# Sync-engine tail of the MoE loop: ordering of the result-plane loads against the last expert visits

A Trainium2 kernel in raw Bass, reviewed for correctness before it was run.

## The reference

~~~python
import jax, jax.numpy as jnp
from jax import lax
import numpy as np
D_MODEL = 1024
BATCH = 1
SEQ = 512
DEPTH = 1
D_MIX = D_MODEL
GDN_HEADS = 4
GDN_DK = 128
GDN_DV = 128
GDN_QK = GDN_HEADS * GDN_DK
GDN_V = GDN_HEADS * GDN_DV
GDN_CONV = 4
GDN_CHUNK = 64
CF_CH = D_MIX - GDN_V
CF_KERNEL = 31
N_EXPERTS = 32
TOP_K = 4
D_FF = D_MODEL
SWIGLU_LIMIT = 7.0
SWIGLU_ALPHA = 1.702
MOE_BLOCK = 128
NORM_EPS = 1e-6
OFF_Q = 0
OFF_K = OFF_Q + GDN_QK
OFF_V = OFF_K + GDN_QK
OFF_Z = OFF_V + GDN_V
OFF_B = OFF_Z + GDN_V
OFF_A = OFF_B + GDN_HEADS
OFF_CF = OFF_A + GDN_HEADS
IN_COLS = OFF_CF + 2 * CF_CH
kernel_name = "hybrid_gdn_conformer_moe_block"
def _rmsnorm(x, w):
    xf = x.astype(jnp.float32)
    y = xf * lax.rsqrt(jnp.mean(xf * xf, axis=-1, keepdims=True) + NORM_EPS)
    return (y * w.astype(jnp.float32)).astype(x.dtype)
def _layernorm(x, w, b):
    xf = x.astype(jnp.float32)
    mu = jnp.mean(xf, axis=-1, keepdims=True)
    xc = xf - mu
    y = xc * lax.rsqrt(jnp.mean(xc * xc, axis=-1, keepdims=True) + NORM_EPS)
    return (y * w.astype(jnp.float32) + b.astype(jnp.float32)).astype(x.dtype)
def _gated_rmsnorm(o, w, z):
    of = o.astype(jnp.float32)
    y = of * lax.rsqrt(jnp.mean(of * of, axis=-1, keepdims=True) + NORM_EPS) * w.astype(jnp.float32)
    return (y * jax.nn.silu(z.astype(jnp.float32))).astype(z.dtype)
def _l2norm(t):
    return t * lax.rsqrt(jnp.sum(t * t, axis=-1, keepdims=True) + NORM_EPS)
def _causal_dwconv(x, w):
    width, ch = w.shape
    return lax.conv_general_dilated(
        x, w[:, None, :].astype(x.dtype), window_strides=(1,), padding=[(width - 1, 0)],
        dimension_numbers=("NWC", "WIO", "NWC"), feature_group_count=ch)
def _chunked_gated_delta_rule(q, k, v, g, beta):
    f32 = jnp.float32
    b, s, h, dk = q.shape
    dv = v.shape[-1]
    c = GDN_CHUNK
    n = s // c
    q = q.astype(f32) * (dk ** -0.5)
    k, v, g, beta = k.astype(f32), v.astype(f32), g.astype(f32), beta.astype(f32)
    def chunks(t):
        return t.reshape(b, n, c, h, -1).transpose(0, 3, 1, 2, 4)
    q, k, v = chunks(q), chunks(k), chunks(v)
    g = g.reshape(b, n, c, h).transpose(0, 3, 1, 2)
    beta = beta.reshape(b, n, c, h).transpose(0, 3, 1, 2)
    g = jnp.cumsum(g, axis=-1)
    causal = jnp.tril(jnp.ones((c, c), dtype=bool))
    strict = jnp.tril(jnp.ones((c, c), dtype=bool), k=-1)
    diff = g[..., :, None] - g[..., None, :]
    decay = jnp.exp(jnp.where(causal, diff, -jnp.inf))
    kb = k * beta[..., None]
    vb = v * beta[..., None]
    a_strict = jnp.where(strict, jnp.einsum("bhncd,bhnmd->bhncm", kb, k) * decay, 0.0)
    lower = jnp.eye(c, dtype=f32) + a_strict
    rhs = jnp.concatenate([vb, kb * jnp.exp(g)[..., None]], axis=-1)
    sol = lax.linalg.triangular_solve(lower, rhs, left_side=True, lower=True, unit_diagonal=True)
    u_val = sol[..., :dv]
    w_key = sol[..., dv:]
    intra = jnp.einsum("bhncd,bhnmd->bhncm", q, k) * decay
    q_dec = q * jnp.exp(g)[..., None]
    k_tail = k * jnp.exp(g[..., -1:] - g)[..., None]
    g_tot = jnp.exp(g[..., -1])
    xs = tuple(jnp.moveaxis(t, 2, 0) for t in (u_val, w_key, q_dec, k_tail, intra, g_tot))
    def step(state, inp):
        u_c, w_c, qd_c, kt_c, in_c, gt_c = inp
        v_new = u_c - jnp.einsum("bhcd,bhde->bhce", w_c, state)
        o_c = jnp.einsum("bhcd,bhde->bhce", qd_c, state) + jnp.einsum("bhcm,bhme->bhce", in_c, v_new)
        state = state * gt_c[..., None, None] + jnp.einsum("bhcd,bhce->bhde", kt_c, v_new)
        return state, o_c
    state0 = jnp.zeros((b, h, dk, dv), f32)
    _, o = lax.scan(step, state0, xs)
    return o.transpose(1, 0, 3, 2, 4).reshape(b, s, h, dv)
def _moe(xn, w_router, b_router, w_gate_up, b_gate_up, w_down, b_down):
    b, s, d = xn.shape
    t = b * s
    xt = xn.reshape(t, d)
    logits = (xt @ w_router + b_router).astype(jnp.float32)
    top_val, top_idx = lax.top_k(logits, TOP_K)
    gates = jax.nn.softmax(top_val, axis=-1)
    p = t * TOP_K
    e_flat = top_idx.reshape(p).astype(jnp.int32)
    tok_flat = jnp.arange(p, dtype=jnp.int32) // TOP_K
    g_flat = gates.reshape(p)
    order = jnp.argsort(e_flat)
    e_s, tok_s, g_s = e_flat[order], tok_flat[order], g_flat[order]
    counts = jnp.bincount(e_s, length=N_EXPERTS).astype(jnp.int32)
    padded = ((counts + MOE_BLOCK - 1) // MOE_BLOCK) * MOE_BLOCK
    start = jnp.cumsum(counts) - counts
    pend = jnp.cumsum(padded)
    pstart = pend - padded
    dest = pstart[e_s] + (jnp.arange(p, dtype=jnp.int32) - start[e_s])
    n_blocks = -(-p // MOE_BLOCK) + N_EXPERTS
    rows = n_blocks * MOE_BLOCK
    row_tok = jnp.full((rows,), t, jnp.int32).at[dest].set(tok_s)
    row_gate = jnp.zeros((rows,), jnp.float32).at[dest].set(g_s)
    blk_start = jnp.arange(n_blocks, dtype=jnp.int32) * MOE_BLOCK
    blk_exp = jnp.minimum(jnp.searchsorted(pend, blk_start, side="right"), N_EXPERTS - 1)
    x_pad = jnp.concatenate([xt, jnp.zeros((1, d), xt.dtype)], axis=0)
    xb = x_pad[row_tok].reshape(n_blocks, MOE_BLOCK, d)
    def expert_block(args):
        x_blk, e = args
        hid = x_blk @ w_gate_up[e] + b_gate_up[e]
        gate, up = hid[:, :D_FF], hid[:, D_FF:]
        gate = jnp.minimum(gate, SWIGLU_LIMIT)
        up = jnp.clip(up, -SWIGLU_LIMIT, SWIGLU_LIMIT)
        glu = gate * jax.nn.sigmoid(SWIGLU_ALPHA * gate)
        return ((up + 1.0) * glu) @ w_down[e] + b_down[e]
    yb = lax.map(expert_block, (xb, blk_exp))
    weighted = yb.reshape(rows, d).astype(jnp.float32) * row_gate[:, None]
    y = jax.ops.segment_sum(weighted, row_tok, num_segments=t + 1)[:t]
    return y.astype(xn.dtype).reshape(b, s, d)
def setup_inputs(seed: int = 0) -> dict:
    key = jax.random.key(seed)
    ks = jax.random.split(key, 20)
    f32 = jnp.float32
    nrm = lambda k, shape, sc: jax.random.normal(k, shape, f32) * sc
    return {
        "x": jax.random.normal(ks[0], (BATCH, SEQ, D_MODEL), f32),
        "attn_norm_w": 1.0 + nrm(ks[1], (DEPTH, D_MODEL), 0.02),
        "w_in": nrm(ks[2], (DEPTH, D_MODEL, IN_COLS), D_MODEL ** -0.5),
        "gdn_conv_w": nrm(ks[3], (DEPTH, GDN_CONV, 2 * GDN_QK + GDN_V), GDN_CONV ** -0.5),
        "gdn_a_log": jnp.log(jax.random.uniform(ks[4], (DEPTH, GDN_HEADS), f32, 1.0, 16.0)),
        "gdn_dt_bias": nrm(ks[5], (DEPTH, GDN_HEADS), 0.1),
        "gdn_norm_w": 1.0 + nrm(ks[6], (DEPTH, GDN_DV), 0.02),
        "cf_dw_w": nrm(ks[7], (DEPTH, CF_KERNEL, CF_CH), CF_KERNEL ** -0.5),
        "cf_dw_b": nrm(ks[8], (DEPTH, CF_CH), 0.02),
        "cf_ln_w": 1.0 + nrm(ks[9], (DEPTH, CF_CH), 0.02),
        "cf_ln_b": nrm(ks[10], (DEPTH, CF_CH), 0.02),
        "w_out": nrm(ks[11], (DEPTH, D_MIX, D_MODEL), D_MIX ** -0.5),
        "ffn_norm_w": 1.0 + nrm(ks[12], (DEPTH, D_MODEL), 0.02),
        "w_router": nrm(ks[13], (DEPTH, D_MODEL, N_EXPERTS), D_MODEL ** -0.5),
        "b_router": nrm(ks[14], (DEPTH, N_EXPERTS), 0.01),
        "w_gate_up": nrm(ks[15], (DEPTH, N_EXPERTS, D_MODEL, 2 * D_FF), D_MODEL ** -0.5),
        "b_gate_up": nrm(ks[16], (DEPTH, N_EXPERTS, 2 * D_FF), 0.02),
        "w_down": nrm(ks[17], (DEPTH, N_EXPERTS, D_FF, D_MODEL), D_FF ** -0.5),
        "b_down": nrm(ks[18], (DEPTH, N_EXPERTS, D_MODEL), 0.02),
        "final_norm_w": 1.0 + nrm(ks[19], (D_MODEL,), 0.02),
    }
def reference(x, attn_norm_w, w_in, gdn_conv_w, gdn_a_log, gdn_dt_bias, gdn_norm_w,
              cf_dw_w, cf_dw_b, cf_ln_w, cf_ln_b, w_out, ffn_norm_w, w_router, b_router,
              w_gate_up, b_gate_up, w_down, b_down, final_norm_w):
    b, s, _ = x.shape
    for l in range(DEPTH):
        h = _rmsnorm(x, attn_norm_w[l])
        proj = h @ w_in[l]
        qkv = jax.nn.silu(_causal_dwconv(proj[..., OFF_Q:OFF_Z], gdn_conv_w[l]))
        q = _l2norm(qkv[..., :GDN_QK].astype(jnp.float32).reshape(b, s, GDN_HEADS, GDN_DK))
        k = _l2norm(qkv[..., GDN_QK:2 * GDN_QK].astype(jnp.float32).reshape(b, s, GDN_HEADS, GDN_DK))
        v = qkv[..., 2 * GDN_QK:].reshape(b, s, GDN_HEADS, GDN_DV)
        z = proj[..., OFF_Z:OFF_B].reshape(b, s, GDN_HEADS, GDN_DV)
        beta = jax.nn.sigmoid(proj[..., OFF_B:OFF_A].astype(jnp.float32))
        g = -jnp.exp(gdn_a_log[l].astype(jnp.float32)) * jax.nn.softplus(
            proj[..., OFF_A:OFF_CF].astype(jnp.float32) + gdn_dt_bias[l].astype(jnp.float32))
        o = _chunked_gated_delta_rule(q, k, v, g, beta)
        out_a = _gated_rmsnorm(o, gdn_norm_w[l], z).reshape(b, s, GDN_V)
        cf = proj[..., OFF_CF:]
        u = cf[..., :CF_CH] * jax.nn.sigmoid(cf[..., CF_CH:])
        u = _causal_dwconv(u, cf_dw_w[l]) + cf_dw_b[l]
        u = jax.nn.silu(_layernorm(u, cf_ln_w[l], cf_ln_b[l]))
        mix = jnp.concatenate([out_a.astype(x.dtype), u.astype(x.dtype)], axis=-1)
        x = x + mix @ w_out[l]
        x = x + _moe(_rmsnorm(x, ffn_norm_w[l]), w_router[l], b_router[l],
                     w_gate_up[l], b_gate_up[l], w_down[l], b_down[l])
    return _rmsnorm(x, final_norm_w)
_drawn_inputs = setup_inputs
def setup_inputs(seed=0):
    import zlib
    import numpy as np
    out = dict(_drawn_inputs(seed))
    spreads = {}
    factors = {'gdn_dt_bias': 4.383, 'b_gate_up': 5.714, 'b_down': 6.606, 'final_norm_w': 2.831}
    for name, (base, spread) in spreads.items():
        noise = np.random.default_rng([zlib.crc32(name.encode()), seed]).standard_normal(out[name].shape)
        drawn = base * np.exp(spread * noise) if base else spread * noise
        out[name] = __import__('jax').numpy.asarray(drawn.astype(out[name].dtype))
    for name, factor in factors.items():
        out[name] = (out[name] * factor).astype(out[name].dtype)
    return out
~~~

## The kernel before

This version passed the check below.

Parts that the change does not touch are left out, as marked.

~~~python
from contextlib import ExitStack
import concourse.bass as bass
from concourse import mybir
F32 = mybir.dt.float32
I32 = mybir.dt.int32
BF16 = mybir.dt.bfloat16
ALU = mybir.AluOpType
ACT = mybir.ActivationFunctionType
AX_X = mybir.AxisListType.X
P = 128
CHUNK = 64
TOP_K = 4
EPS = 1e-6
LIMIT = 7.0
ALPHA = 1.702
GROUP = 32
GROUPS = 4
CAP = GROUP * GROUPS
STAGES = 4
MID = 16
def block_kernel(nc, x, attn_norm_w, w_in, gdn_conv_w, gdn_a_log, gdn_dt_bias, gdn_norm_w, cf_dw_w, cf_dw_b,
                 cf_ln_w, cf_ln_b, w_out, ffn_norm_w, w_router, b_router, w_gate_up, b_gate_up, w_down,
                 b_down, final_norm_w, out):
    _, SEQ, D = x.shape
    H = gdn_a_log.shape[1]
    DK = gdn_norm_w.shape[1]
    QK = H * DK
    CF = cf_dw_w.shape[2]
    TAPS = cf_dw_w.shape[1]
    CONV = gdn_conv_w.shape[1]
    E = w_router.shape[2]
    T = SEQ // P
    KC = D // P
    CT = CF // P
    TH = T * H
    HALF = D // 2
    QD = D // 4
    PAD = TAPS - 1
    OFF_Z = 3 * QK
    OFF_BA = OFF_Z + QK
    OFF_CF = OFF_BA + 2 * H
    SLOT = 2 * D
    NR_ROWS = SEQ
    PAST = 4 * SEQ
    PADS = TOP_K * PAST
    ROUNDS_MAX = -(-SEQ // CAP)
# ... lines 47 to 51 left out
    with ExitStack() as ctx:
        def sb(name, cols, dt=F32):
            return ctx.enter_context(nc.sbuf_tensor(name, [P, cols], dt))
        def sem(name):
            return ctx.enter_context(nc.semaphore(name))
# ... lines 57 to 101 left out
        HS = T * CHUNK
# ... lines 103 to 127 left out
        LEVELS = [1, 2, 4, 8, 16, 32]
# ... lines 129 to 148 left out
        PT = take(CT, 52)
# ... lines 150 to 173 left out
        S = view(sqbuf, 0, H, P)
# ... lines 175 to 182 left out
        GT = vbuf[0:E, :]
# ... lines 184 to 189 left out
        sg = view(zrows, 0, GROUPS, KC * GROUP)
        u2 = view(zrows, CAP * 8, GROUPS, KC * GROUP)
        g2 = view(intra, 0, GROUPS, KC * GROUP)
        actT = view(intra, CAP * 8, GROUPS, KC * GROUP)
        yb = view(rows, 0, GROUPS, QD)
        y_end = view(wq, CAP * 16, GROUPS, QD)
        finw = rows[:, D:2 * D]
        fin = view(hbuf, 0, T, D)
        PLANES = [None, view(dslots, 0, T, D), view(ring, 4 * SLOT, T, D), view(ring, 6 * SLOT, T, D)]
        FIRST_PLANE = [view(convbuf, 0, 2, D), view(qkbuf, 0, 2, D)]
        xT_first = view(sqbuf, 0, GROUPS, KC * GROUP)
        EARLY = {4: rows[:, 0:SLOT], 5: wq[:, SLOT:2 * SLOT]}
        bank = [ctx.enter_context(nc.psum_tensor(f"bank{i}", [P, 512], F32)) for i in range(8)]
        xn_dram = nc.dram_tensor("xn_rows", [NR_ROWS, D], F32, kind="Internal").ap()
        y_dram = nc.dram_tensor("y_rows", [TOP_K * NR_ROWS, D], F32, kind="Internal").ap()
        xn_q = xn_dram.rearrange("r (j n) -> (r j) n", j=4)
        y_q = y_dram.rearrange("r (j n) -> (r j) n", j=4)
        x_in = [sem(f"x_in{t}") for t in range(T)]
        tile_in = [sem(f"tile_in{t}") for t in range(T)]
        slot_in = [sem(f"slot_in{i}") for i in range(12)]
        param_in, gate_in, bias_in, late_in, wr_in = (sem(n) for n in
                                                      ("param_in", "gate_in", "bias_in", "late_in", "wr_in"))
        early_in, first_in = sem("early_in"), sem("first_in")
        plane_in = [sem(f"plane_in{k}") for k in range(TOP_K - 1)]
        last_out, scattered_last = sem("last_out"), sem("scattered_last")
        added = sem("added")
        xn_out = [sem(f"xn_out{i}") for i in range(2)]
        act_self, dve_self, pool_self = sem("act_self"), sem("dve_self"), sem("pool_self")
        consts_ready, masks_ready = sem("consts_ready"), sem("masks_ready")
        params_turned, params_ready, bias_turned, bias_ready = (sem(n) for n in (
            "params_turned", "params_ready", "bias_turned", "bias_ready"))
        rstdx_ready, xs_ready, x_turned, h_act, h_dve = (sem(n) for n in (
            "rstdx_ready", "xs_ready", "x_turned", "h_act", "h_dve"))
        ab_done, ab_copied, ab_turned, g_ready, gsum_done, gc_ready = (sem(n) for n in (
            "ab_done", "ab_copied", "ab_turned", "g_ready", "gsum_done", "gc_ready"))
        cnt_read = sem("cnt_read")
        ab_dve, ab_act, ga_ready, fold_ready = sem("ab_dve"), sem("ab_act"), sem("ga_ready"), sem("fold_ready")
        proj_done, proj_act, proj_dve = (sem(n) for n in ("proj_done", "proj_act", "proj_dve"))
        conv_ready, tanh_ready, silu_ready, sq_ready = (sem(n) for n in (
            "conv_ready", "tanh_ready", "silu_ready", "sq_ready"))
        ssum_done, rs_ready, norm_ready = sem("ssum_done"), sem("rs_ready"), sem("norm_ready")
        gcb_done, kk_done, qk_done, kv_turned = (sem(n) for n in ("gcb_done", "kk_done", "qk_done", "kv_turned"))
        diff_ready, dec_ready, dmask_ready, egb_ready = (sem(n) for n in (
            "diff_ready", "dec_ready", "dmask_ready", "egb_ready"))
        a_ready, in_ready, kv_ready, qd_ready = (sem(n) for n in ("a_ready", "in_ready", "kv_ready", "qd_ready"))
        p_done, p_ready, xx_done, xx_ready = (sem(n) for n in ("p_done", "p_ready", "xx_done", "xx_ready"))
        uw_done, uw_ready = sem("uw_done"), sem("uw_ready")
        cacc_ready, mean_done, xc_ready, csq_ready, var_done, crs_ready, cy_ready, cth_ready, cmix_ready = (
            sem(n) for n in ("cacc_ready", "mean_done", "xc_ready", "csq_ready", "var_done", "crs_ready",
                             "cy_ready", "cth_ready", "cmix_ready"))
        ws_done, vn_ready, su_done, s_ready, o_done, o_copied = (sem(n) for n in (
            "ws_done", "vn_ready", "su_done", "s_ready", "o_done", "o_copied"))
        osq_ready, oss_ready, ors_ready, mix_ready, mix_turned, mixT_ready = (sem(n) for n in (
            "osq_ready", "oss_ready", "ors_ready", "mix_ready", "mix_turned", "mixT_ready"))
        op_done, x2_ready, rstd2_ready, xn_ready, xn_turned, xnT_ready = (sem(n) for n in (
            "op_done", "x2_ready", "rstd2_ready", "xn_ready", "xn_turned", "xnT_ready"))
        lgT_done, lgT_copied, lg_done, mx_ready, ex_ready, gate_ready = (sem(n) for n in (
            "lgT_done", "lgT_copied", "lg_done", "mx_ready", "ex_ready", "gate_ready"))
        pos_done, route_ready = sem("pos_done"), sem("route_ready")
        gm_ready, tg_ready, xnT_half = sem("gm_ready"), sem("tg_ready"), sem("xnT_half")
        gt_done, gt_copied, bd_done, acc_ready = (sem(n) for n in ("gt_done", "gt_copied", "bd_done", "acc_ready"))
        hot_ready, idx_done, idx_ready, gathered, xt_ready = (sem(n) for n in (
            "hot_ready", "idx_done", "idx_ready", "gathered", "xt_ready"))
        gu_used, hid_ready, g2_ready, sg_ready, act_ready = (sem(n) for n in (
            "gu_used", "hid_ready", "g2_ready", "sg_ready", "act_ready"))
        d_used, y_ready, scattered, y_last = sem("d_used"), sem("y_ready"), sem("scattered"), sem("y_last")
        d_last = sem("d_last")
        g2_last, sg_last, act_last = sem("g2_last"), sem("sg_last"), sem("act_last")
        fss_ready, fin_ready, pool_step, landed = (sem(n) for n in ("fss_ready", "fin_ready", "pool_step",
                                                                    "landed"))
        router_ready, rows_known = sem("router_ready"), sem("rows_known")
        norm_halved, csum_ready = sem("norm_halved"), sem("csum_ready")
        class Own:
            def __init__(self, eng, s):
                self.eng, self.s, self.n = eng, s, 0
            def mark(self, ins):
                ins.then_inc(self.s, 1)
                self.n += 1
            def settle(self):
                self.eng.wait_ge(self.s, self.n)
        TILES = [("cf", i // 2, i % 2) for i in range(2 * CT)]
        TILES += [("qkv", i // 3, i % 3) for i in range(3 * H)]
        TILES += [("z", t, 0) for t in range(T)]
        NT = len(TILES)
        Q0 = 2 * CT
        Z0 = Q0 + 3 * H
        CF_A, CF_B = OFF_CF, OFF_CF + CF
        UNITS = [CF_A, CF_B, CF_A + 256, CF_B + 256, 0, QK, 2 * QK, 256, QK + 256, 2 * QK + 256]
        UNIT_OF = {}
        for i in range(2 * CT):
            UNIT_OF[i] = (2 * (i // 4) + i % 2, (i // 2) % 2)
        for i in range(3 * H):
            UNIT_OF[Q0 + i] = (4 + 3 * (i // 6) + i % 3, (i // 3) % 2)
        NU = len(UNITS) + 2
        LAST_TILE = {}
        for i, (u, _) in UNIT_OF.items():
            LAST_TILE[u] = max(LAST_TILE.get(u, 0), i)
        LAST_TILE[NU - 2] = LAST_TILE[NU - 1] = NT - 1
        GDN_STEPS = 16
        XX_STEPS = 2 * len(LEVELS) - 1
        PER_SLOT = [5, 5, 6]
        def gdn_of(s):
            if s < Q0 + 4 or s >= Q0 + 4 + 3 * H:
                return None, []
            h, k = divmod(s - Q0 - 4, 3)
            a = sum(PER_SLOT[:k])
            return h, list(range(a, a + PER_SLOT[k]))
        def unit_ap(u):
            return view(ring, (u % 8) * SLOT, KC, 256) if u < NU - 2 else view(ring, (u % 8) * SLOT, 4, 512)
        def tokens_left(engine, i):
            return engine.value_load(left[0:1, bass.ds(i, 1)], min_val=0, max_val=SEQ)
        def visits_less_two(engine):
            return engine.value_load(n_iter[0:1, 0:1], min_val=E - 2, max_val=E * ROUNDS_MAX - 2)
        def bank_of(s):
            return bank[s % 3] if s < Z0 else bank[(s - Z0) % 2]
        MEAN_BANK = bank[2]
        MEAN_AT, VAR_AT = Z0, Z0 + 1
        PAIRS = [(bank[0], bank[1]), (bank[2], bank[7])]
        BIAS_PAIR = (bank[6], bank[7])
        block = ctx.enter_context(nc.Block())
        @block.sync
        def _(sp):
            sp.dma_start(xr[:, 0, :], x2d[0:P, :]).then_inc(x_in[0], 16)
            for i, v in enumerate((cf_dw_b, cf_ln_w, cf_ln_b)):
                sp.dma_start(prow[TAPS + i:TAPS + i + 1, :], v).then_inc(param_in, 16)
            sp.dma_start(prow[34:46, :], gdn_conv_w[0].rearrange("w (s c) -> (w s) c", s=3)).then_inc(param_in, 16)
            sp.dma_start(prow[46:48, :], attn_norm_w.rearrange("o (r c) -> (o r) c", r=2)).then_inc(param_in, 16)
            sp.dma_start(prow[48:50, :], ffn_norm_w.rearrange("o (r c) -> (o r) c", r=2)).then_inc(param_in, 16)
            for u in range(NU):
                if u >= 8:
                    sp.wait_ge(proj_done, LAST_TILE[u - 8] + 1)
                if u < NU - 2:
                    src = win[:, :, UNITS[u]:UNITS[u] + 256]
                else:
                    c = 4 * (u - NU + 2)
                    src = win[:, c:c + 4, OFF_Z:OFF_Z + QK]
                sp.dma_start(unit_ap(u), src).then_inc(slot_in[u % 8], 16)
            for i in range(4):
                sp.wait_ge(proj_done, LAST_TILE[4 + i] + 1)
                sp.dma_start(view(ring, (4 + i) * SLOT, 2, D), wout[:, 2 * i:2 * i + 2, :]).then_inc(
                    slot_in[4 + i], 16)
            def rows_of(e, c):
                return w_gate_up[0, e].rearrange("(p c) n -> p c n", c=KC)[:, c, :]
            def gate_up(i, c):
                src = w_gate_up[0, i % E].rearrange("(p c) n -> p c n", c=KC)[:, c:c + 2, :]
                sp.dma_start(view(ring, c * SLOT, 2, SLOT), src).then_inc(slot_in[c], 16)
            def down_rows(e, u, n=2):
                return w_down[0, e].rearrange("(p c) n -> p c n", c=KC)[:, 2 * u:2 * u + n, :]
            def down_pair(i, u):
                e = i % E if i is not None else E - 2
                sp.dma_start(view(dslots, u * SLOT, 4, D), down_rows(e, u, 4)).then_inc(slot_in[8 + u], 16)
            def down(i, u):
                e = i % E if i is not None else E - 2
                sp.dma_start(view(dslots, u * SLOT, 2, D), down_rows(e, u)).then_inc(slot_in[8 + u], 16)
            sp.wait_ge(proj_done, NT)
            for t in range(T):
                sp.dma_start(x2[:, t, :], x2d[t * P:(t + 1) * P, :]).then_inc(tile_in[t], 16)
            for c in (0, 2):
                gate_up(0, c)
            sp.wait_ge(cmix_ready, CT)
            down(0, 0)
            sp.wait_ge(su_done, 2 * T)
            for c in (4, 5):
                sp.dma_start(EARLY[c], rows_of(0, c)).then_inc(early_in, 16)
            sp.wait_ge(op_done, T)
            gate_up(0, 6)
            for i in range(2):
                sp.wait_ge(xn_out[i], 16 * T // 2)
            gate_up(1, 4)
            sp.wait_ge(first_in, 32)
            sp.wait_ge(gathered, 32)
            down(0, 1)
            down_pair(0, 2)
            sp.wait_ge(route_ready, 1)
            m = visits_less_two(sp)
            for c in (0, 2, 6):
                sp.wait_ge(gu_used, c + 2)
                gate_up(1, c)
            with sp.Fori(2, m + 1) as i:
                for c in range(0, KC, 2):
                    sp.wait_ge(gu_used, (i - 1) * KC + c + 2)
                    gate_up(i, c)
                for u in (0, 2):
                    sp.wait_ge(d_used, (i - 1) * 4 + u + 2)
                    down_pair(i - 1, u)
            def plane(k):
                return y_dram[k * NR_ROWS:(k + 1) * NR_ROWS, :].rearrange("(t p) d -> p t d", p=P)
            for c in range(0, KC, 2):
                if c == 4:
                    sp.wait_ge(landed, m * 16 + 16)
                    for half in range(2):
                        sp.dma_start(FIRST_PLANE[half], plane(0)[:, 2 * half:2 * half + 2, :]).then_inc(plane_in[0], 16)
                    for u in (0, 2):
                        sp.wait_ge(d_used, m * 4 + (u + 2))
                        down_pair(None, u)
                sp.wait_ge(gu_used, m * KC + (c + 2))
                gate_up(E - 1, c)
            for u in range(4):
                sp.wait_ge(gu_used, m * KC + (KC + u + 1))
                sp.dma_start(view(ring, u * SLOT, 2, D), down_rows(E - 1, u)).then_inc(slot_in[u], 16)
            sp.wait_ge(d_used, m * 4 + 8)
            sp.wait_ge(landed, m * 16 + 32)
            sp.dma_start(PLANES[1], plane(1)).then_inc(plane_in[1], 16)
            sp.wait_ge(gu_used, m * KC + 2 * KC)
            sp.wait_ge(scattered, m * (16 * GROUPS) + 16 * GROUPS)
            sp.dma_start(PLANES[2], plane(2)).then_inc(plane_in[2], 16)
            sp.wait_ge(scattered_last, 16 * GROUPS)
            for t in range(T):
                sp.dma_start(PLANES[3][:, t, :], plane(3)[:, t, :]).then_inc(tile_in[t], 16)
            for t in range(T):
                sp.wait_ge(fin_ready, t + 1)
                sp.dma_start(out2d[t * P:(t + 1) * P, :], fin[:, t, :]).then_inc(last_out, 16)
            sp.wait_ge(last_out, 16 * T)
        @block.gpsimd
        def _(pool):
            own = Own(pool, pool_self)
            def sel(v, pattern, base, ch, op=ALU.is_ge):
                own.mark(nc.gpsimd.affine_select(out=v, in_=v, compare_op=op, fill=0.0, base=base,
                                                 pattern=pattern, channel_multiplier=ch))
                own.settle()
            own.mark(nc.gpsimd.memset(consts[:, 0:14 * P], 1.0))
            own.mark(nc.gpsimd.memset(lmask1t, 1.0))
            for b in preb:
                own.mark(nc.gpsimd.memset(b[:, 0:CONV - 1], 0.0))
            own.mark(nc.gpsimd.memset(epst, EPS))
            own.mark(nc.gpsimd.memset(zero1, 0.0))
            own.mark(nc.gpsimd.memset(one1, 1.0))
            own.settle()
            nc.gpsimd.affine_select(out=ident, in_=ident, compare_op=ALU.is_equal, fill=0.0, base=0,
                                    pattern=[[-1, P]], channel_multiplier=1).then_inc(consts_ready, 1)
            pool.wait_ge(consts_ready, 1)
            two = lambda v: v.rearrange("p (i w) -> p i w", i=2)
            sel(triu, [[1, P]], 0, -1)
            sel(two(triu), [[-CHUNK, 2], [0, CHUNK]], 0, 1)
            sel(two(blk), [[-CHUNK, 2], [0, CHUNK]], 0, 1)
            sel(two(blk), [[CHUNK, 2], [0, CHUNK]], CHUNK - 1, -1)
            sel(half0, [[0, P]], CHUNK - 1, -1)
            sel(half1, [[0, P]], -CHUNK, 1)
            sel(strict, [[-1, P]], -1, 1)
            sel(two(strict), [[CHUNK, 2], [0, CHUNK]], CHUNK - 1, -1)
            sel(trif, [[1, P]], 0, -1)
            for s in LEVELS[1:]:
                n = P // (2 * s)
                v = lmask[s].rearrange("p (i w) -> p i w", i=n)
                sel(v, [[-2 * s, n], [0, 2 * s]], 0, 1)
                sel(v, [[2 * s, n], [0, 2 * s]], s - 1, -1)
                sel(v, [[0, n], [1, 2 * s]], -s, 0)
            v = lmask1t.rearrange("p (i w) -> p i w", w=2)
            sel(v, [[2, P // 2], [0, 2]], 1, -1)
            sel(v, [[-2, P // 2], [0, 2]], -1, 1)
            sel(v, [[0, P // 2], [-1, 2]], 0, 0)
            def chunks_only(out, full):
                own.mark(nc.gpsimd.tensor_tensor(out, full[:, 0:CHUNK], full[:, CHUNK:P], ALU.add))
            chunks_only(lmask1c, lmask1t)
            for s in LEVELS[1:]:
                chunks_only(lmaskc[s], lmask[s])
            chunks_only(strictc, strict)
            chunks_only(triuc, triu)
            chunks_only(identc, ident)
            own.mark(nc.gpsimd.iota(iota_e, pattern=[[1, E]], base=0, channel_multiplier=0,
                                    allow_small_or_imprecise_dtypes=True))
            own.mark(nc.gpsimd.iota(thr, pattern=[[CAP, ROUNDS_MAX - 1]], base=CAP, channel_multiplier=0,
                                    allow_small_or_imprecise_dtypes=True))
            own.mark(nc.gpsimd.iota(tokp, pattern=[[0, 1]], base=0, channel_multiplier=4,
                                    allow_small_or_imprecise_dtypes=True))
            own.mark(nc.gpsimd.iota(view(slot_no, 0, GROUPS, 4, GROUP),
                                    pattern=[[GROUP, GROUPS], [0, 4], [1, GROUP]], base=1, channel_multiplier=0,
                                    allow_small_or_imprecise_dtypes=True))
            for j in range(4):
                a = GROUP * j
                own.settle()
                own.mark(nc.gpsimd.memset(past[a:a + GROUP, :], float(PADS + j)))
            own.settle()
            nc.gpsimd.memset(ubuf[:, :, 0:PAD], 0.0).then_inc(masks_ready, 1)
            def square(h, part):
                n = 2 * h + part
                pool.wait_ge(silu_ready, 3 * h + part + 1)
                if n >= 2:
                    pool.wait_ge(norm_ready, n - 1)
                src = (qT, kT)[part][h % 2]
                nc.gpsimd.tensor_tensor(sq[n % 2], src, src, ALU.mult).then_inc(sq_ready, 1)
            def mask_decays(h):
                bc = lambda m: m.rearrange("p (o c) -> p o c", o=1).to_broadcast([P, T, CHUNK])
                pool.wait_ge(dec_ready, 2 * h + 1)
                own.mark(nc.gpsimd.tensor_tensor(Dm, Dm, bc(strictc), ALU.mult))
                own.settle()
                nc.gpsimd.tensor_tensor(Dm, Dm, beta[:, :, h:h + 1].to_broadcast([P, T, CHUNK]), ALU.mult
                                        ).then_inc(dmask_ready, 1)
                pool.wait_ge(dec_ready, 2 * h + 2)
                nc.gpsimd.tensor_tensor(DT, DT, bc(triuc), ALU.mult).then_inc(dmask_ready, 1)
            pool.wait_ge(ga_ready, 1)
            for s in range(Q0, NT + 1):
                h, steps = gdn_of(s)
                if 0 in steps:
                    mask_decays(h)
                i = s - 1 - Q0
                if 0 <= i < 3 * H and i % 3 < 2:
                    square(*divmod(i, 3))
                if s == MEAN_AT:
                    pool.wait_ge(cacc_ready, 2)
                    own.mark(nc.gpsimd.tensor_tensor(csum, cacc[:, 0, :], cacc[:, 1, :], ALU.add))
                    own.settle()
                    pool.wait_ge(cacc_ready, 3)
                    nc.gpsimd.tensor_tensor(csum, csum, cacc[:, 2, :], ALU.add).then_inc(csum_ready, 1)
            for t in range(T):
                pool.wait_ge(o_copied, 2 * t + 2)
                if t >= 1:
                    pool.wait_ge(oss_ready, t)
                nc.gpsimd.tensor_tensor(osq, osb[t % 2], osb[t % 2], ALU.mult).then_inc(osq_ready, 1)
            tgv = view(tg, 0, T, E, 6)
            def split(t):
                g, r = Gm[:, t, :], Gr[:, t, :]
                part = lambda k: tgv[:, t, :, k:k + 1].rearrange("p e o -> p (e o)")
                pool.wait_ge(gm_ready, t + 1)
                own.mark(nc.gpsimd.tensor_copy(part(2), g))
                own.settle()
                own.mark(nc.gpsimd.tensor_tensor(r, g, part(2), ALU.subtract))
                own.settle()
                own.mark(nc.gpsimd.tensor_copy(part(3), r))
                own.settle()
                own.mark(nc.gpsimd.tensor_tensor(r, r, part(3), ALU.subtract))
                own.settle()
                nc.gpsimd.tensor_copy(part(4), r).then_inc(tg_ready, 1)
            for t in range(T):
                if t == T - 1:
                    split(t - 1)
                pool.wait_ge(xn_ready, t + 1)
                pool.dma_start(xn_dram[t * P:(t + 1) * P, :], xn[:, t % 2, :]).then_inc(xn_out[t % 2], 16)
                if 1 <= t < T - 1:
                    split(t - 1)
            split(T - 1)
            def fetch_rows(now, numbers, stage, copies):
                nc.gpsimd.tensor_copy(now[:, :], numbers[:, bass.ds(stage * GROUPS, GROUPS)]).then_inc(rows_known, 1)
                pool.wait_ge(rows_known, copies)
                pool.sem_inc(pool_step, 1)
            def gather(g, numbers=idx_in, done=gathered):
                pool.indirect_dma_start(out=xg[:, g, :], out_offset=None, in_=xn_q,
                                        in_offset=bass.IndirectOffsetOnAxis(ap=numbers[:, g:g + 1], axis=0),
                                        bounds_check=PAST - 1, oob_is_err=False).then_inc(done, 16)
            def scatter(g, numbers=idx_out, y=yb, done=scattered):
                pool.indirect_dma_start(out=y_q,
                                        out_offset=bass.IndirectOffsetOnAxis(ap=numbers[:, g:g + 1], axis=0),
                                        in_=y[:, g, :], in_offset=None, bounds_check=PADS - 1,
                                        oob_is_err=False).then_inc(done, 16)
            def idle(k, done):
                pool.dma_start(spare[0:1, k * H:(k + 1) * H], gdn_dt_bias[0:1, :]).then_inc(done, 16)
            def full_or_idle(i, full, empty):
                tokens = tokens_left(pool, i)
                with pool.If(tokens > 2 * GROUP):
                    full(2)
                    with pool.If(tokens > 3 * GROUP):
                        full(3)
                    with pool.Else():
                        empty(3)
                with pool.Else():
                    empty(2)
                    empty(3)
            pool.wait_ge(idx_ready, 1)
            pool.sem_inc(rows_known, 1)
            for i in range(2):
                pool.wait_ge(xn_out[i], 16 * T // 2)
            for g in range(2):
                gather(g, idx, first_in)
            for g in range(2, GROUPS):
                gather(g, idx)
            pool.wait_ge(idx_ready, 2)
            pool.wait_ge(xt_ready, 2)
            fetch_rows(idx_in, idx, 1, 2)
            for g in range(GROUPS):
                gather(g)
            pool.wait_ge(route_ready, 1)
            m = visits_less_two(pool)
            pool.sem_inc(landed, 32)
            pool.wait_ge(idx_ready, 3)
            pool.wait_ge(xt_ready, 3)
            fetch_rows(idx_in, idx, 2, 3)
            for g in range(GROUPS):
                gather(g)
            with pool.Fori(1, m + 1) as i:
                pool.wait_ge(idx_ready, i + 3)
                pool.wait_ge(xt_ready, i + 3)
                pool.sem_inc(pool_step, 1)
                fetch_rows(idx_in, idx, (i + 2) % STAGES, i * 2 + 2)
                for g in range(2):
                    gather(g)
                full_or_idle(i + 2, gather, lambda g: idle(g - 2, gathered))
                pool.wait_ge(y_ready, i + 1)
                pool.sem_inc(pool_step, 1)
                fetch_rows(idx_out, place, (i - 1) % STAGES, i * 2 + 3)
                for g in range(2):
                    scatter(g)
                full_or_idle(i - 1, scatter, lambda g: idle(g, scattered))
                pool.wait_ge(scattered, i * (16 * GROUPS))
                pool.sem_inc(landed, 16)
            fetch_rows(idx_out, place, (E - 2) % STAGES, m * 2 + 4)
            pool.wait_ge(gathered, m * (16 * GROUPS) + (48 * GROUPS - 32))
            pool.sem_inc(pool_step, 1)
            fetch_rows(idx_in, place, (E - 1) % STAGES, m * 2 + 5)
            pool.wait_ge(y_ready, m + 2)
            pool.sem_inc(pool_step, 1)
            for g in range(2):
# ... lines 591 to 612 left out
        def _(act):
            own = Own(act, act_self)
            A = nc.scalar.activation
# ... lines 616 to 872 left out
            def visit(i):
                sigmoid_gate(i + 1)
                act.wait_ge(d_used, i * 4 + 4)
                act.wait_ge(landed, i * 16 + 16)
                results((i - 1) % STAGES)
# ... lines 878 to 881 left out
            with act.Fori(MID, m + 1) as i:
                visit(i)
            act.wait_ge(d_used, m * 4 + 8)
            act.wait_ge(landed, m * 16 + 32)
            results((E - 2) % STAGES)
# ... lines 887 to 906 left out
        def _(dve):
            own = Own(dve, dve_self)
            V = nc.vector
# ... lines 910 to 1309 left out
            STEPS_IDX = 4
# ... lines 1311 to 1371 left out
            TURNS = (0, 2, 3, 1)
# ... lines 1373 to 1385 left out
            def act_part(e, visit, base):
# ... lines 1387 to 1408 left out
                dve.wait_ge(s, c)
                dve.wait_ge(d_used, visit * 4)
                flat = lambda v: v.rearrange("p g n -> p (g n)")
                V.scalar_tensor_tensor(out=flat(actT), in0=flat(u2), scalar=1.0, in1=flat(g2), op0=ALU.add,
                                       op1=ALU.mult).then_inc(act_ready, 1)
            STEPS_ACT = 2 * GROUPS + 2
            LOOP_OWN = STEPS_IDX + STEPS_ACT
# ... lines 1416 to 1486 left out
            dve.wait_ge(gu_used, m * KC + 2 * KC)
            dve.wait_ge(d_used, m * 4 + 4)
            last_act()
            for k in range(1, TOP_K - 1):
# ... lines 1491 to 1510 left out
        def _(pe):
            M = nc.tensor.matmul
            TR = nc.tensor.transpose
# ... lines 1514 to 1599 left out
            TF = [(t, f) for t in range(T) for f in range(2)]
# ... lines 1601 to 1667 left out
            AT = {0: (1, 3, 5, 7, 8), 5: (2, 4, 5, 7, 8), 10: (1, 2, 4, 5, 7, 8)}
# ... lines 1669 to 1886 left out
            m = visits_less_two(pe)
            pe.sem_inc(d_used, 4)
            def gu_mm(c, g, first=False):
                w = view(ring, c * SLOT, 2, D)
# ... lines 1891 to 1950 left out
            def down(i, tokens):
                for u in range(4):
# ... lines 1953 to 1960 left out
                    down_mm(u, 0)
                    down_mm(u, 1).then_inc(d_used, 1)
            tokens = tokens_left(pe, 0)
            pe.wait_ge(xt_ready, 1)
# ... lines 1965 to 2024 left out
_INS = ['x', 'attn_norm_w', 'w_in', 'gdn_conv_w', 'gdn_a_log', 'gdn_dt_bias', 'gdn_norm_w', 'cf_dw_w', 'cf_dw_b',
        'cf_ln_w', 'cf_ln_b', 'w_out', 'ffn_norm_w', 'w_router', 'b_router', 'w_gate_up', 'b_gate_up', 'w_down',
        'b_down', 'final_norm_w']
def kernel(**inputs):
# ... lines 2029 to 2034 left out
    for name in _INS:
        a = _np.ascontiguousarray(inputs[name])
        arrays[f"in_{name}_dram"] = a
        args.append(nc.dram_tensor(f"in_{name}_dram", a.shape, _mybir.dt.from_np(a.dtype), kind="ExternalInput").ap())
    shape = tuple(inputs['x'].shape)
    args.append(nc.dram_tensor("out_0_dram", shape, _mybir.dt.float32, kind="ExternalOutput").ap())
# ... lines 2041 to 2044 left out
~~~

## The change

After the expert loop, the sync engine streams the last expert's weights and reads the scattered expert results back from DRAM, one plane per top-k rank, the second to fourth of them into SBUF regions that the weights no longer need. The change shortens the chain of waits in front of the second plane's load. That load is now issued once the scatter that completes the plane has landed, following the waits already made on the gate/up weight slots. The aim is to overlap more of the read-back with the remaining matmuls.

~~~diff
--- before.py
+++ after.py
@@ -386,9 +386,8 @@
                 gate_up(E - 1, c)
             for u in range(4):
                 sp.wait_ge(gu_used, m * KC + (KC + u + 1))
                 sp.dma_start(view(ring, u * SLOT, 2, D), down_rows(E - 1, u)).then_inc(slot_in[u], 16)
-            sp.wait_ge(d_used, m * 4 + 8)
             sp.wait_ge(landed, m * 16 + 32)
             sp.dma_start(PLANES[1], plane(1)).then_inc(plane_in[1], 16)
             sp.wait_ge(gu_used, m * KC + 2 * KC)
             sp.wait_ge(scattered, m * (16 * GROUPS) + 16 * GROUPS)
~~~

## The check

The check is the build for the chip, then a run in the instruction-level simulator with its race detector on. The run must end, and the outputs must be finite and agree with the reference within bounds. The ways it can end:

A. it passes
B. a data race: two accesses to the same memory (SBUF, PSUM or DRAM) that nothing orders, a PSUM bank conflict among them
C. a semaphore race: a wait that different increments can meet, or an increment or clear that is not ordered with a wait and can change what the wait sees
D. deadlock or hang: instructions wait on each other for ever, whether the build finds the cycle, the simulator stops, or the run times out
E. NaN or inf turns up in an output or on the way
F. wrong values: finite, but they differ from the reference by more than the check allows
G. a read of memory that was never written or still holds another tile's data, or an access out of bounds
H. the build refuses the kernel: no space, an operand or instruction that the hardware rules do not allow, or a check of the builder such as low-precision accumulation
I. the chip stops the program with an error

## The review, before the run

The change removes `sp.wait_ge(d_used, m * 4 + 8)` ahead of `sp.dma_start(PLANES[1], plane(1))`. `PLANES[1]` is `view(dslots, 0, T, D)`, which is 4 × 1024 columns starting at column 0 of `dslots`. `down_pair(None, u)` loads visit m's down weights (expert E-2) at `u * SLOT`, with SLOT = 2048. Its u = 0 load, `view(dslots, 0, 4, D)`, therefore covers exactly the bytes the plane will overwrite.

**What the removed value meant.** PE starts with `pe.sem_inc(d_used, 4)`, and each visit's `down` adds 4. After visit k, `d_used` is 4k + 8, so `m*4+8` means that visit m's down matmuls have finished. Visit m+1 takes its down weights from `ring` (`down_rows(E - 1, u)`), so visit m is the last reader of `dslots`.

**What still stands before the DMA.**
- `landed >= m*16+32`: Pool adds 32 before the loop and 16 on each of trips 1..m, so this is met at the end of trip m. That trip scatters stage `(i - 1) % STAGES`, which is visit m-1, after `y_ready >= m+1`. This proves down(m-1) only. ACT itself waits on `d_used >= m*4+8` and then on this same `landed` value before `results((E - 2) % STAGES)`, so `landed` cannot depend on visit m's results.
- `gu_used >= m*KC + 12`, the last wait of the `u` loop: visit m+1 has consumed gate/up chunks 0..3. It covers down(m) only if PE issues the whole of down(m) before those chunks.
- `d_used >= m*4+4`, from `down_pair(None, 2)`: this is down(m-1).
- The weight DMA into the same bytes is on the SP queue too. The Trainium skill's "DMA: Bandwidth & Descriptors" page says queue order does not order completion. SP never waits on `slot_in[8]`. The removed wait also covered this write-after-write, through PE's wait on the weights.

**PE order.** That part of the PE code is left out, so it must be inferred. In the loop SP loads `gate_up(i)` and then `down_pair(i-1)`. ACT does `sigmoid_gate(i + 1)` before `results((i - 1) % STAGES)`. Both fit gate/up(i) followed by down(i-1), which hides the activation work.

In the tail, down(E-2) is loaded after chunks 0..3 of `gate_up(E - 1, c)` and before chunks 4..7. That suggests down(m) runs after chunk 3 or after chunk 7. In either case `gu_used = m*8+12` can be reached with down(m) still to run. The later `gu_used >= m*KC + 2*KC` comes after the DMA has been issued, so it cannot help.

PE's reads of `dslots`, and the write that filled it, are then unordered with the plane DMA. In practice the plane load sits behind large weight loads, so the values might survive. A race detector judges ordering rather than luck.

**Checked and safe.**
- DRAM side of plane 1: the second of four distinct experts is at most E-3. With one round that is visit m-1, and `landed = 16m+32` covers its scatter.
- Planes 2 and 3: `ring` slots 4–7 are guarded by `gu_used = m*8+16`, and their scatters by `scattered` and `scattered_last`.
- Down weights of E-1 into `ring` slots 0..3: each waits for `gu_used = 8m+8+u+1`.
- Semaphore totals: only a wait is removed, so no count changes and no new deadlock appears.
- Shapes, dtypes, bounds and numerics are unchanged.

**Least trusted place:** the `PLANES[1]` load over the `dslots` bytes that visit m's down matmuls read. The one way out is a PE tail that finishes down(m) before chunk 3 of visit m+1, which would make the wait redundant. The load order argues against that.

Chances: A 0.14, B 0.79, C 0.01, D 0.01, E 0.01, F 0.03, G 0.01, H 0, I 0.
Forecast: B

## The result

The version failed with a data race.

~~~text
RaceCondition: Single-core race (core 0)
WRITE(dslots) without proper synchronization with prior op READ(dslots) which is PE instruction #6573, but this WRITE is only synchronized with PE instructions through #6556. The current op is SDMA packets on HWDGE queue of SP (qSPDynamicHW) engines 0,1,2,3,4,5,6,7,8,9,10,11,12,13,14,15 (#225 on engine 0).
Prior Instruction I-6067 :  PE Matmult out=[dt.float32@bank4_set+256:[[512, 32], [1, 256]]] in=[dt.float32@dslots_set:[[8192, 128], [1, 256]], dt.float32@intra_set+1280:[[2048, 128], [1, 32]]] start_tensor_calc=False stop_tensor_calc=False tile_size=(128, 32) tile_position=(0, 0) 
Current Instruction I-241 :  SP DMACopy wait:S[landed]>=R[SP_tmp_238] out=[dt.float32@dslots_set:[[8192, 128], [1024, 4], [1, 1024]]] in=[dt.float32@y_rows_set+524288:[[1024, 128], [131072, 4], [1, 1024]]] queue=qSPDynamicHW mode=Copy oob_is_err=True cce_op=AluOpType.bypass single_packet=False ant_dge_precooked=True  update:S[plane_in1]+=16
  F
~~~

## The repair

A later version passed the same check. Against the failing version:

~~~diff
--- before.py
+++ after.py
@@ -382,18 +382,19 @@
                     for u in (0, 2):
                         sp.wait_ge(d_used, m * 4 + (u + 2))
                         down_pair(None, u)
                 sp.wait_ge(gu_used, m * KC + (c + 2))
                 gate_up(E - 1, c)
             for u in range(4):
                 sp.wait_ge(gu_used, m * KC + (KC + u + 1))
                 sp.dma_start(view(ring, u * SLOT, 2, D), down_rows(E - 1, u)).then_inc(slot_in[u], 16)
             sp.wait_ge(landed, m * 16 + 32)
+            sp.wait_ge(d_used, m * 4 + 8)
             sp.dma_start(PLANES[1], plane(1)).then_inc(plane_in[1], 16)
             sp.wait_ge(gu_used, m * KC + 2 * KC)
             sp.wait_ge(scattered, m * (16 * GROUPS) + 16 * GROUPS)
             sp.dma_start(PLANES[2], plane(2)).then_inc(plane_in[2], 16)
             sp.wait_ge(scattered_last, 16 * GROUPS)
             for t in range(T):
                 sp.dma_start(PLANES[3][:, t, :], plane(3)[:, t, :]).then_inc(tile_in[t], 16)
             for t in range(T):
                 sp.wait_ge(fin_ready, t + 1)
~~~

## Why

**The bytes.** `PLANES[1]` is `view(dslots, 0, T, D)`, which is 4 × 1024 = 4096 columns from column 0. The tool prints the same destination, `dslots_set:[[8192, 128], [1024, 4], [1, 1024]]`. The prior read is `dslots_set:[[8192, 128], [1, 256]]`, columns 0 to 255, so the two overlap. That read is a PE matmul whose other operand starts at `intra_set+1280`. `actT` is a view of `intra` starting at CAP*8 = 1024, so this is a down-projection matmul with its weights in `dslots`.

**What the removed wait did.** `pe.sem_inc(d_used, 4)` sets the base, and each of the four units of `down` adds 1. After visit k the value is 4 + 4(k + 1) = 4k + 8. The wait `sp.wait_ge(d_used, m * 4 + 8)` therefore means that all of visit m's down matmuls are complete. The weights of E-1 go into `ring`, so visit m is the last that SP loads down weights into `dslots` for.

**What remained.**
- `sp.wait_ge(d_used, m * 4 + (u + 2))` reaches at most 4m + 4, which is the end of visit m-1.
- `sp.wait_ge(gu_used, m * KC + (KC + u + 1))` reaches m*8 + 12, the fourth gate/up chunk of visit m+1.
- `sp.wait_ge(landed, m * 16 + 32)` is met at the end of Pool's trip m, which scatters visit m-1.

None of these counts visit m's down matmuls. The `gu_used` wait would cover them only if PE had issued them before that fourth chunk. The tool decides this point: the write is "only synchronized with PE instructions through #6556", and the read is #6573. The conflicting matmul lies 17 PE instructions past the last one that SP's waits prove complete. The DMA itself carries `wait:S[landed]>=R[SP_tmp_238]`, the last wait left in front of it.

**The repair.** The single added line, `sp.wait_ge(d_used, m * 4 + 8)`, restores the missing order. It holds the DMA until the last matmul of visit m's `down` has incremented `d_used`. PE completes matmuls in program order, so every earlier read of `dslots` is then finished as well. This is a cure and not a silenced check, because the overwrite cannot begin while the weights are still needed. The wait now follows the `landed` wait, where the version that passed first had it in front. That order makes no difference to the race: both values only rise, and both must be met before the DMA is issued.

A narrower wait may be enough. The plane covers only the first two units of `dslots`, which are consumed at 4 + 4m + 2 = 4m + 6. Waiting for `m * 4 + 6` should cover them if the tail counts its units in the same order (not run).

**Not settled.** The message does not name the visit of the read. The count makes visit m the one left uncovered, and the repair agrees. The message also does not say which wait supplied #6556. A gap of 17 fits down(m) starting soon after the fourth gate/up chunk, but it does not prove that. Whether any value was actually spoiled in the simulator is not shown.

## On a chip

A chip could take harm: nothing would hold the plane DMA back from weights that PE has still to read, and visit m's expert output could then be silently wrong. The Trainium skill, "Trainium Architecture — The Big Picture", says that engines run in parallel and that unsynchronised access to the same memory is a real hazard. Whether the timing would let it happen in a given run is not shown.

## The review in hindsight

The review was right. The deciding step was turning the removed value into a visit: "After visit k, `d_used` is 4k + 8, so `m*4+8` means that visit m's down matmuls have finished." It then gave each remaining wait a visit of its own and found that none counts visit m's down itself, with the `gu_used` wait covering it only under one PE order.

The only open point was PE's order. The review drew it from SP's load order and ACT's waits, marked it as an inference, and named the one order that would have made the wait redundant. The tool's #6556 against #6573 rules that order out.

The review also named a write-after-write between the weight DMA and the plane DMA on the same bytes. The message reports the read and does not test that point separately. One refinement was available from the sizes it had already worked out: the plane overlaps only units 0 and 1 of `dslots`, so a wait for `m * 4 + 6` may do in place of the whole visit, if the tail counts its units in that order (not run).

## What to carry to other kernels

Before dropping a wait as redundant, write down which instruction each remaining wait proves complete, with the base and the increments per trip counted out. Then compare that with the last reader and the last writer of the bytes about to be overwritten. A semaphore on one stage of a pipeline, such as the gate/up chunks or the scatters here, does not by itself prove that a different stage has finished reading the reused buffer; an order between the two, such as the program order of one engine, has to be shown. The tail of a software pipeline deserves its own count, because the last user of a buffer is often found there.
